# A change to a kernel

A Trainium2 kernel in Tile for eight cores. Each change is traced through the code before it is run; then its result is given, and at the end why.

## The inputs

From the reference program:

~~~python
D_MODEL = 1024
BATCH = 1
SEQ = 2048
DEPTH = 1
N_META = 16
ATT_HEADS = 16
HEAD_DIM = 64
ATT_WIDTH = ATT_HEADS * HEAD_DIM
POOL_WINDOWS = (2, 4, 8, 16)
POOL_GROUPS = len(POOL_WINDOWS)
POOL_WIDTH = D_MODEL
POOL_GROUP_WIDTH = POOL_WIDTH // POOL_GROUPS
MIX_WIDTH = ATT_WIDTH + POOL_WIDTH
Q_BLOCK = 128
LN_EPS = 1e-5
DEEPNORM_ALPHA = (2.0 * DEPTH) ** 0.25
DEEPNORM_BETA = (8.0 * DEPTH) ** -0.25
SPLITS = (ATT_WIDTH, 2 * ATT_WIDTH, 3 * ATT_WIDTH, 3 * ATT_WIDTH + ATT_HEADS,
          4 * ATT_WIDTH + ATT_HEADS, 4 * ATT_WIDTH + ATT_HEADS + POOL_WIDTH)
IN_COLS = 4 * ATT_WIDTH + ATT_HEADS + 2 * POOL_WIDTH
kernel_name = 'hybrid_fox_pool_deepnorm_layer'
_drawn_inputs = setup_float32
def setup_float32(seed: int = 0) -> dict:
    key = jax.random.key(0)
    ks = jax.random.split(key, 13)
    f32 = jnp.float32
    x = jax.random.normal(ks[0], (BATCH, SEQ, D_MODEL), f32)
    meta_tokens = jax.random.normal(ks[1], (N_META, D_MODEL), f32)
    ln_in_g = 1.0 + 0.02 * jax.random.normal(ks[2], (D_MODEL,), f32)
    ln_in_b = 0.02 * jax.random.normal(ks[3], (D_MODEL,), f32)
    w_in = jax.random.normal(ks[4], (DEPTH, D_MODEL, IN_COLS), f32) * D_MODEL ** -0.5
    b_forget = (jnp.linspace(1.0, 6.0, ATT_HEADS, dtype=f32)[None, :]
                + 0.1 * jax.random.normal(ks[5], (DEPTH, ATT_HEADS), f32))
    w_pool = jax.random.normal(ks[6], (DEPTH, POOL_GROUPS, POOL_GROUP_WIDTH, POOL_GROUP_WIDTH), f32) * POOL_GROUP_WIDTH ** -0.5
    pool_scale = 1.0 + 0.1 * jax.random.normal(ks[7], (DEPTH, POOL_WIDTH), f32)
    w_out = jax.random.normal(ks[8], (DEPTH, MIX_WIDTH, D_MODEL), f32) * (MIX_WIDTH ** -0.5 * DEEPNORM_BETA)
    ln_g = 1.0 + 0.02 * jax.random.normal(ks[9], (DEPTH, D_MODEL), f32)
    ln_b = 0.02 * jax.random.normal(ks[10], (DEPTH, D_MODEL), f32)
    return {'x': x, 'meta_tokens': meta_tokens, 'ln_in_g': ln_in_g, 'ln_in_b': ln_in_b,
            'w_in': w_in, 'b_forget': b_forget, 'w_pool': w_pool, 'pool_scale': pool_scale,
            'w_out': w_out, 'ln_g': ln_g, 'ln_b': ln_b}
def setup_float32(seed=0):
    import zlib
    import numpy as np
    out = dict(_drawn_inputs(seed))
    spreads = {}
    factors = {'meta_tokens': 8.0,
     'ln_in_g': 2.731,
     'ln_in_b': 2.931,
     'pool_scale': 3.182,
     'ln_g': 2.85,
     'ln_b': 2.921}
    for name, (base, spread) in spreads.items():
        noise = np.random.default_rng([zlib.crc32(name.encode()), seed]).standard_normal(out[name].shape)
        drawn = base * np.exp(spread * noise) if base else spread * noise
        out[name] = __import__('jax').numpy.asarray(drawn.astype(out[name].dtype))
    for name, factor in factors.items():
        out[name] = (out[name] * factor).astype(out[name].dtype)
    return out
def setup_inputs():
    return {k: jnp.asarray(v).astype(jnp.bfloat16) for k, v in setup_float32(0).items()}
~~~

## The kernel

This version passes the check below. Parts that the changes do not touch are left out, as marked.

~~~python
import numpy as np
import ml_dtypes
import concourse.bass as bass
import concourse.tile as tile
from concourse import mybir
from contextlib import ExitStack
BF = mybir.dt.bfloat16
F32 = mybir.dt.float32
AF = mybir.ActivationFunctionType
OP = mybir.AluOpType
D = 1024
SAFE = 4096.0
CAP = 74.0
KD = 8
NB = 4
EPS = 1e-5
ALPHA = 2.0 ** 0.25
GROUPS = [list(range(8))]
CQ, CK, CG, CP, CV, CF, CU = 0, 128, 256, 384, 512, 640, 642
NW = 770
VW = 66
def input_shard_spec():
    ab = ("core_a", "core_b")
    abh = ("core_a", "core_b", "hbm")
    return {
        "w_pool": (None, ab, None, "hbm"),
        "pool_scale": (None, abh),
        "b_forget": (None, abh),
    }
def _consts():
    k = np.arange(128)[:, None]
    i = np.arange(128)[None, :]
    ident = (k == i).astype(np.float32)
    le8 = 8.0 * (k <= i)
    gt = (k > i).astype(np.float32)
    cb = np.concatenate([ident, le8, gt], 1).astype(ml_dtypes.bfloat16)
    pair = 0.5 * ((k % 64) == (i % 64))
    diff = 0.5 * (k == i) - 0.5 * (k == (i + 64) % 128)
    quad = 0.25 * ((k % 32) == (i % 32))
    cf = np.concatenate([k <= i, np.ones((128, 128)), pair, diff, quad], 1)
    bands = []
    for core in range(8):
        w = 2 << (core // 2)
        main = ((i - k >= 0) & (i - k < w)) / w - ident
        t = np.arange(16)[None, :]
        prev = (t + 128 - k < w) / w
        meta = ((t + 16 - k < w) & (k < 16)) / w
        bands.append(np.concatenate([main, prev, meta], 1))
    return cb, cf.astype(np.float32), np.stack(bands).astype(ml_dtypes.bfloat16)
def kernel(tc, ins, outs):
    nc = tc.nc
    out = outs[0]
    x, meta = ins["x"], ins["meta_tokens"]
    w_in = ins["w_in"][0].rearrange("(k p) c -> p k c", p=128)
    w_out = ins["w_out"][0].rearrange("(k p) c -> p k c", p=128)
    cb_np, cf_np, band_np = _consts()
    cb_d = nc.inline_tensor(cb_np, name="cbt")
    cf_d = nc.inline_tensor(cf_np, name="cft")
    band_d = nc.inline_tensor(band_np, name="bandt")
    pid_s = nc.sync.partition_id()
    pid_a = nc.scalar.partition_id()
    V, S, G, T = nc.vector, nc.scalar, nc.gpsimd, nc.tensor
    with ExitStack() as es:
        pool = lambda name, bufs=1: es.enter_context(tc.sbuf_pool(name=name, bufs=bufs))
        one = pool("one")
        reg = pool("reg")
        sm = pool("sm", 3)
        ptp = pool("ptp", 19)
        wk = pool("wk", 2)
        psS = es.enter_context(tc.psum_pool(name="psS", bufs=2))
        psG = es.enter_context(tc.psum_pool(name="psG", bufs=2))
        psO = es.enter_context(tc.psum_pool(name="psO", bufs=2))
        def sb(name, shape, dt=BF):
            return one.tile(shape, dt, name=name)
        hT = [sb(f"hT{b}", [128, 8, KD, 64]) for b in range(NB)]
        recv = [sb(f"recv{b}", [128, 8, 2, 64]) for b in range(NB - 1)]
        recvP3 = sb("recvP3", [128, 8, 2, 32])
        recvA3 = [sb(f"recvA3{i}", [128, 8, 32]) for i in range(2)]
        flags = sb("flags", [128, 8, 2])
        shared = [flags[:]] + [t[:] for t in hT + recv + [recvP3] + recvA3]
        cc = es.enter_context(tc.collective(replica_groups=GROUPS, shared_outs=shared, sems=26))
        sems = list(cc.sems)
        def bcast(dst, src, **pat):
            sem = sems.pop(0)
            return sem, cc.remote_dma_broadcast_einops(dst, src, remote_sem=sem, **pat)
        def arrive(tok, dst):
            cc.wait_inc(tok[0], tok[1], acquire=[dst])
        ld, lda = nc.sync.dma_start, nc.scalar.dma_start
        cf = sb("cf", [128, 640], F32)
        lda(out=cf[:, 256:512], in_=cf_d[:, 256:512])
        le_f, ones_f, pair_f, diff_f, quad_f = (cf[:, 128 * i:128 * i + 128] for i in range(5))
        cb = sb("cb", [128, 384])
        lda(out=cb[:], in_=cb_d[:, :])
        ident, le8, gt = cb[:, 0:128], cb[:, 128:256], cb[:, 256:384]
        xo = sb("xo", [128, NB, 512])
        xsrc = x[0, :, :].rearrange("(g r t) d -> r t g d", g=NB, r=8)
        for h in range(2):
            ld(out=xo[64 * h:64 * h + 64, 0, :], in_=x[0, bass.ds(pid_s * 64, 64), 512 * h:512 * h + 512])
        raw = reg.tile([128, KD, CU], BF, name="raw", offset=0)
        rawu = reg.tile([128, KD, 256], BF, name="rawu", offset=10272)
        ld(out=rawu[:], in_=w_in[:, :, bass.ds((pid_s // 2) * 256 + 4112, 256)])
        lng = sb("lng", [128, KD])
        lnb = sb("lnb", [128, KD])
        lda(out=lng[:], in_=ins["ln_in_g"].rearrange("(k p) -> p k", p=128))
        wpool = sb("wpool", [128, 2, 128])
        ld(out=wpool[:], in_=ins["w_pool"][0, 0].rearrange("(c p) e -> p c e", p=128))
        for h in range(2):
            ld(out=xo[64 * h:64 * h + 64, 1:NB, :],
               in_=xsrc[bass.ds(pid_s, 1), :, 1:NB, 512 * h:512 * h + 512].rearrange("o t g d -> (o t) g d"))
        lda(out=raw[:, :, CV:CV + 128], in_=w_in[:, :, bass.ds(pid_a * 128 + 2048, 128)])
        lda(out=lnb[:], in_=ins["ln_in_b"].rearrange("(k p) -> p k", p=128))
        lda(out=raw[:, :, CF:CF + 2], in_=w_in[:, :, bass.ds(pid_a * 2 + 3072, 2)])
        xm = reg.tile([16, D], BF, name="xm", offset=24608)
        ld(out=xm[:], in_=meta[:, :])
        bfo = sb("bfo", [128, 2])
        ld(out=bfo[:], in_=ins["b_forget"][0:1, :].partition_broadcast(128).rearrange("p o c -> p (o c)"))
        vec = {}
        g2q, b2q = sb("g2q", [128, 256]), sb("b2q", [128, 256])
        res3 = sb("res3", [128, 2, 256])
        band = sb("band", [128, 160])
        psc = sb("psc", [128, 1])
        def load_kq():
            ld(out=raw[:, :, CK:CK + 128], in_=w_in[:, :, bass.ds(pid_s * 128 + 1024, 128)])
            ld(out=raw[:, :, CQ:CQ + 128], in_=w_in[:, :, bass.ds(pid_s * 128, 128)])
        def load_rest():
            ld(out=raw[:, :, CG:CG + 128], in_=w_in[:, :, bass.ds(pid_s * 128 + 3088, 128)])
            ld(out=raw[:, :, CP:CP + 128], in_=w_in[:, :, bass.ds(pid_s * 128 + 5136, 128)])
            ld(out=cf[:, 0:256], in_=cf_d[:, 0:256])
            ld(out=cf[:, 512:640], in_=cf_d[:, 512:640])
            ld(out=band[:], in_=band_d[bass.ds(pid_s, 1), :, :].rearrange("o p c -> (o p) c"))
            ld(out=psc[:], in_=ins["pool_scale"][0].rearrange("(p o) -> p o", o=1))
            for nm, src in (("g1", ins["ln_in_g"][:]), ("b1", ins["ln_in_b"][:]), ("g2", ins["ln_g"][0]), ("b2", ins["ln_b"][0])):
                vec[nm] = sb(nm, [128, 512])
                for h in range(2):
                    ld(out=vec[nm][64 * h:64 * h + 64, :], in_=src[512 * h:512 * h + 512].partition_broadcast(64))
            t3 = sb("t3", [128, 2, 512])
            vec["x3"] = t3[:, 0, :].rearrange("p (s f) -> p s f", s=2)
            vec["g1q"], vec["b1q"] = t3[:, 1, 0:256], t3[:, 1, 256:512]
            vec["g2q"], vec["b2q"] = g2q[:], b2q[:]
            x3 = x[0, 1536:2048, :].rearrange("(s r i) d -> r i s d", s=2, r=8)
            for c in range(4):
                ld(out=vec["x3"][32 * c:32 * c + 32, :, :],
                   in_=x3[bass.ds(pid_s, 1), :, :, 256 * c:256 * c + 256].rearrange("o i s d -> (o i) s d"))
                for nm, src in (("g1q", ins["ln_in_g"][:]), ("b1q", ins["ln_in_b"][:]), ("g2q", ins["ln_g"][0]), ("b2q", ins["ln_b"][0])):
                    ld(out=vec[nm][32 * c:32 * c + 32, :], in_=src[256 * c:256 * c + 256].partition_broadcast(32))
        wo = {}
        def load_wo():
            for q in (2, 3, 0, 1):
                w = reg.tile([128, 4, D], BF, name=f"wo{q}", offset=8192 * q)
                if q > 1:
                    G.memset(w[0:1, 0, 0:8], 0.0)
                nc.sync.dma_start(out=w[:], in_=w_out[:, 4 * q:4 * q + 4, :])
                for i in range(4):
                    wo[4 * q + i] = w[:, i, :]
        mhalf = sb("mhalf", [128, 1], F32)
        V.memset(mhalf[:], -0.5)
        def half_stats(srcs):
            return stats_b(stats_a(srcs))
        def stats_a(srcs):
            n = len(srcs)
            st = sm.tile([128, 3, 6], F32, name="st")
            mv = sm.tile([128, 3, 2], F32, name="mv")
            for i, src in enumerate(srcs):
                V.bn_stats(out=st[:, i, :], in_=src)
                V.bn_aggr(out=mv[:, i, :], in_=st[:, i:i + 1, :])
            return n, mv
        def stats_b(a, ps=(psG, "g")):
            n, mv = a
            pm = ps[0].tile([128, 3, 3], F32, name=ps[1])
            T.matmul(pm[:, 0:2, :n], pair_f, mv[:, :n, :].rearrange("p n s -> p s n"), start=True, stop=True)
            T.matmul(pm[:, 2, :n], diff_f, mv[:, :n, 0], start=True, stop=True)
            dm = sm.tile([128, 3], F32, name="dmn")
            V.tensor_copy(dm[:, :n], pm[:, 2, :n])
            V.tensor_tensor(dm[:, :n], dm[:, :n], pm[:, 2, :n], op=OP.mult)
            var = sm.tile([128, 3], F32, name="var")
            V.scalar_tensor_tensor(var[:, :n], dm[:, :n], EPS, pm[:, 1, :n], op0=OP.add, op1=OP.add)
            mean = sm.tile([128, 3], F32, name="mean", bufs=4)
            V.tensor_copy(mean[:, :n], pm[:, 0, :n])
            rr = sm.tile([128, 3], F32, name="rr", bufs=4)
            G.tensor_tensor(rr[:, :n], var[:, :n], mhalf[:, 0:1].broadcast_to([128, n]), op=OP.pow)
            return [(mean[:, i:i + 1], rr[:, i:i + 1]) for i in range(n)]
        own = {}
        def own_n(g, mr):
            own[g] = mr
            z = ptp.tile([128, 2, 512], BF, name="pt")[:, 0, :]
            V.tensor_scalar(z, xo[:, g, :], mr[0], mr[1], op0=OP.subtract, op1=OP.mult)
            return z
        def own_z(g, z):
            pt = psO.tile([128, 4, 128], BF, name="o")
            for c in range(4):
                T.transpose(pt[:, c, :], z[:, c * 128:(c + 1) * 128], ident)
            ht = reg.tile([128, 2, 4, 64], BF, name=f"hto{g}", offset=28704 + 1024 * g)
            V.tensor_copy(ht[:], pt[:].rearrange("p c (h t) -> p h c t", h=2))
            hsem[g] = bcast(hT[g][:].rearrange("p r k t -> p r (k t)"), ht[:].rearrange("p h c t -> p (h c t)"),
                            repeat="R p f -> S p R f")
        hsem = {}
        res, ends, fins = {}, {}, {}
        def residual(g):
            mean, rr = own[g]
            res[g] = sb(f"res{g}", [128, 512])
            t = wk.tile([128, 512], F32, name="r")
            V.scalar_tensor_tensor(t[:], xo[:, g, :], mean, vec["g1"][:], op0=OP.subtract, op1=OP.mult)
            V.scalar_tensor_tensor(res[g][:], t[:], rr, vec["b1"][:], op0=OP.mult, op1=OP.add)
        def quad_a(src, step=lambda: None):
            st = sm.tile([128, 6], F32, name="st4")
            mv = sm.tile([128, 2], F32, name="mv4")
            V.bn_stats(out=st[:], in_=src)
            step()
            V.bn_aggr(out=mv[:], in_=st[:])
            step()
            V.scalar_tensor_tensor(mv[:, 1:2], mv[:, 0:1], mv[:, 0:1], mv[:, 1:2], op0=OP.mult, op1=OP.add)
            step()
            return mv
        def quad_b(mv, step=lambda: None):
            pm = psO.tile([128, 2], F32, name="o")
            T.matmul(pm[:], quad_f, mv[:], start=True, stop=True)
            step()
            mean = sm.tile([128, 2], F32, name="mean4", bufs=2)
            V.tensor_copy(mean[:], pm[:])
            step()
            var = sm.tile([128, 1], F32, name="var4")
            V.scalar_tensor_tensor(var[:], mean[:, 0:1], mean[:, 0:1], mean[:, 1:2], op0=OP.mult, op1=OP.subtract)
            V.tensor_scalar(var[:], var[:], -1.0, EPS, op0=OP.mult, op1=OP.add)
            rr = sm.tile([128, 1], F32, name="rr4")
            G.tensor_tensor(rr[:], var[:], mhalf[:], op=OP.pow)
            return mean[:, 0:1], rr[:]
        def residual3a():
            ends["x"] = [quad_a(vec["x3"][:, i, :]) for i in range(2)]
        def residual3b():
            for i, mv in enumerate(ends["x"]):
                mean, rr = quad_b(mv)
                t = wk.tile([128, 512], F32, name="r")[:, 0:256]
                V.scalar_tensor_tensor(t, vec["x3"][:, i, :], mean, vec["g1q"], op0=OP.subtract, op1=OP.mult)
                V.tensor_scalar(t, t, rr, ALPHA, op0=OP.mult, op1=OP.mult)
                V.scalar_tensor_tensor(res3[:, i, :], vec["b1q"], ALPHA, t, op0=OP.mult, op1=OP.add)
        lngf = sb("lngf", [128, KD], F32)
        lnb8 = reg.tile([128, KD, 128], BF, name="lnb8", offset=22560)
        wg = sb("wg", [128, KD, NW])
        ug = reg.tile([128, KD, 256], BF, name="ug", offset=14368)
        ugT = reg.tile([128, 2, D], BF, name="ugT", offset=18464)
        def fold(eng, dst, src, c0, n, ks=range(KD)):
            for k in ks:
                if eng is S:
                    S.mul(dst[:, k, c0:c0 + n], src[:, k, c0:c0 + n], lngf[:, k:k + 1])
                else:
                    eng.tensor_scalar(dst[:, k, c0:c0 + n], src[:, k, c0:c0 + n], lngf[:, k:k + 1], None, op0=OP.mult)
        def ufoldT():
            for c in range(2):
                pt = psG.tile([128, 1024], BF, name="g")
                for k in range(KD):
                    T.transpose(pt[:, k * 128:(k + 1) * 128], ug[:, k, c * 128:(c + 1) * 128], ident)
                S.copy(ugT[:, c, :], pt[:]) if c else V.tensor_copy(ugT[:, c, :], pt[:])
        def ufoldM():
            pu = psS.tile([128, 2, 4, 128], F32, name="s")
            for half in range(2):
                for kk in range(4):
                    k = half * 4 + kk
                    for c in range(2):
                        T.matmul(pu[:, half, kk, :], ugT[:, c, k * 128:(k + 1) * 128], wpool[:, c, :], start=(c == 0), stop=(c == 1))
                S.copy(wg[:, half * 4:half * 4 + 4, CU:CU + 128], pu[:, half, :, :])
# ... lines 261 to 264 left out
        def bias_of(cols, dst0):
            pb = psO.tile([128, 16], F32, name="o")
            for n, c0 in enumerate(cols):
                for k in range(KD):
                    T.matmul(pb[:, n:n + 1], raw[:, k, c0:c0 + 128], lnb[:, k:k + 1], start=(k == 0), stop=(k == KD - 1))
            V.tensor_copy(bias[:, dst0:dst0 + len(cols)], pb[:, 0:len(cols)])
        def bias_f():
            pb = psG.tile([128, 2], F32, name="g")
            for k in range(KD):
                T.matmul(pb[:], lnb8[:, k, :], raw[:, k, CF:CF + 2], start=(k == 0), stop=(k == KD - 1))
            V.tensor_add(fb[:], pb[:], bfo[:])
# ... lines 276 to 292 left out
        def meta_block():
            st = sm.tile([128, 2, 6], F32, name="stm", bufs=1)
            for h in range(2):
                V.bn_stats(out=st[:16, h, :], in_=xm[:, h * 512:(h + 1) * 512])
            mv = sm.tile([128, 2], F32, name="mvm", bufs=1)
            V.bn_aggr(out=mv[:16, :], in_=st[:16, :, :])
            var = sm.tile([128, 1], F32, name="varm", bufs=1)
            V.tensor_scalar(var[:16, :], mv[:16, 1:2], EPS, None, op0=OP.add)
            rr = sm.tile([128, 1], F32, name="rrm", bufs=1)
            G.tensor_tensor(rr[:16, :], var[:16, :], mhalf[:16, :], op=OP.pow)
            mst.extend([mv, rr])
        mst = []
        def meta_n():
            mv, rr = mst
            zm = reg.tile([16, D], BF, name="zm", offset=26656)
            V.tensor_scalar(zm[:], xm[:], mv[:16, 0:1], rr[:16, 0:1], op0=OP.subtract, op1=OP.mult)
            mst.append(zm)
        def meta_z():
            zm = mst[2]
            pt = psO.tile([128, KD, 16], BF, name="o")
            for k in range(KD):
                T.transpose(pt[:, k, :], zm[:, k * 128:(k + 1) * 128], ident[:16, :16])
            V.tensor_copy(hTm[:], pt[:])
        def vfu_out(pv, t, rows):
            S.copy(Vall[:rows, t, :, 0:64], pv[:rows, 0:128].rearrange("p (h c) -> p h c", h=2))
            V.tensor_copy(Uall[:rows, t, :], pv[:rows, 130:258])
            V.tensor_add(lf[:rows, t, :], pv[:rows, 128:130], fb[:rows, :])
        def vfu_meta():
            pv = psO.tile([128, 512], F32, name="o")
            for k in range(KD):
                T.matmul(pv[:16, 0:258], hTm[:, k, :], wg[:, k, CV:NW], start=(k == 0), stop=(k == KD - 1))
            vfu_out(pv, 0, 16)
        def vfu_mm(pv, b, j, c0, c1):
            for k in range(KD):
                for i in range(2):
                    T.matmul(pv[64 * i:64 * i + 64, c0:c1], hT[b][:, 2 * j + i, k, :], wg[:, k, CV + c0:CV + c1],
                             start=(k == 0), stop=(k == KD - 1))
        def vfu_block(b, js=range(4)):
            for j in js:
                pv = psG.tile([128, 512], F32, name="g")
                vfu_mm(pv, b, j, 0, 258)
                vfu_out(pv, 4 * b + 1 + j, 128)
        def warm(n):
            junk = psO.tile([128, 512], F32, name="o")
            for _ in range(n):
                T.matmul(junk[:, 0:384], ident, cb[:], start=True, stop=True)
        def cstage(t0, n):
            z = lf[:, t0:t0 + n, :]
            za = sm.tile([128, 17, 2], F32, name="za", bufs=1)
            zv = za[:, :n, :]
            V.scalar_tensor_tensor(zv, z, -1.0, z, op0=OP.mult, op1=OP.min)
            S.activation(zv, zv, AF.Exp)
            S.activation(zv, zv, AF.Ln, bias=1.0)
            V.scalar_tensor_tensor(z, z, 0.0, zv, op0=OP.min, op1=OP.subtract)
        def cstage2(t0, n):
            z = lf[:, t0:t0 + n, :]
            pc = psO.tile([128, 2, 34], F32, name="o")
            flat = z.rearrange("p t h -> p (t h)")
            T.matmul(pc[:, 0, :2 * n], le_f, flat, start=True, stop=True)
            T.matmul(pc[:, 1, :2 * n], ones_f, flat, start=True, stop=True)
            V.tensor_copy(cin[:, t0:t0 + n, :].rearrange("p t h -> p (t h)"), pc[:, 0, :2 * n])
            V.tensor_copy(tot[:, t0:t0 + n, :].rearrange("p t h -> p (t h)"), pc[:, 1, :2 * n])
# ... lines 355 to 358 left out
        def decay():
# ... lines 360 to 375 left out
            run = sm.tile([128, NB, 3, 2], F32, name="run", bufs=1)
# ... lines 377 to 392 left out
        def wv(b):
            t0 = 4 * b + 1
            for s0, n in ((0, 1), (1, 2), (3, 3)):
                G.tensor_tensor(vsi[:, b, s0:s0 + n, :, 0:65], Vall[:, t0:t0 + n, :, 0:65],
                                eb[:, 14 * b + s0:14 * b + s0 + n, :].unsqueeze(3).broadcast_to([128, n, 2, 65]), op=OP.mult)
        def wvb(b, eng=V):
            t0 = 4 * b + 1
            o = VB0[b]
            eng.tensor_tensor(vsb[:, o:o + t0, :, 0:65], Vall[:, 0:t0, :, 0:65],
                            eb[:, 56 + o:56 + o + t0, :].unsqueeze(3).broadcast_to([128, t0, 2, 65]), op=OP.mult)
        Dm = {}
        def dmats(t):
            dm = wk.tile([128, 2, 128], BF, name="dm", bufs=10)
            G.tensor_tensor(dm[:], gt.unsqueeze(1).broadcast_to([128, 2, 128]),
                            lf[:, t, :].unsqueeze(2).broadcast_to([128, 2, 128]), op=OP.mult)
            Dm[t] = dm
        def proj(b, c0):
            pq = psG.tile([128, 512], F32, name="g")
            for k in range(KD):
                T.matmul(pq[:], wg[:, k, c0:c0 + 128], hT[b][:, :, k, :], start=(k == 0), stop=(k == KD - 1))
            return pq
        def kq(b):
            pq = proj(b, CK)
            V.tensor_scalar(kT[:, 4 * b + 1:4 * b + 5, :].rearrange("p t c -> p (t c)"), pq[:], bias[:, 1:2], None, op0=OP.add)
        def qq(b):
            pq = proj(b, CQ)
            V.tensor_scalar(qT[b][:], pq[:], bias[:, 0:1], None, op0=OP.add)
        def kmeta():
            pq = psO.tile([128, 512], F32, name="o")
            for k in range(KD):
                T.matmul(pq[:, :16], wg[:, k, CK:CK + 128], hTm[:, k, :], start=(k == 0), stop=(k == KD - 1))
            V.tensor_scalar(kT[:, 0, :16], pq[:, :16], bias[:, 1:2], None, op0=OP.add)
# ... lines 425 to 436 left out
        def bound_sq(p):
            flat = [ptp.tile([128, 2, 512], BF, name="pt")[:].rearrange("p h q -> p (h q)") for _ in range(2)]
            S.activation(flat[0], kT[:, 8 * p + 1:8 * p + 9, :].rearrange("p t c -> p (t c)"), AF.Square)
            for i in range(2):
                S.activation(flat[1][:, 512 * i:512 * i + 512], qT[2 * p + i][:], AF.Square)
            tiles = [f[:, 128 * t:128 * t + 128] for f in flat for t in range(8)]
            if p == 0:
                sqm = sm.tile([128, 128], BF, name="sqm", bufs=1)
                S.activation(sqm[:], kT[:, 0, :], AF.Square)
                tiles = [sqm[:]] + tiles
            sqs[p] = tiles
        def bound_a(p):
            n = len(sqs[p]) - 8
            pn = psO.tile([128, 17, 2], F32, name="o")
            for t, sq in enumerate(sqs[p]):
                T.matmul(pn[:, t, :], sq, hsel[:], start=True, stop=True)
            mx4 = sm.tile([128, 4], BF, name="mx4", bufs=1)
            V.tensor_reduce(out=mx4[:, 0:2], in_=pn[:, 0:n, :].rearrange("p t h -> p h t"), op=OP.max, axis=mybir.AxisListType.X)
            V.tensor_reduce(out=mx4[:, 2:4], in_=pn[:, n:n + 8, :].rearrange("p t h -> p h t"), op=OP.max, axis=mybir.AxisListType.X)
            sqs[p] = mx4
        def bound_b(p):
            mx4 = sqs[p]
            pt = psO.tile([4, 128], BF, name="o")
            T.transpose(pt[:], mx4[:], ident)
            t4 = sm.tile([4, 1], F32, name="t4", bufs=1)
            V.tensor_reduce(out=t4[:], in_=pt[:], op=OP.max, axis=mybir.AxisListType.X)
            dg = sm.tile([4, 4], BF, name="dg", bufs=1)
            V.tensor_scalar(dg[:], ident[0:4, 0:4], t4[:, 0:1], None, op0=OP.mult)
            sqs[p] = dg
        def bound_c(p):
            pb = psO.tile([128, 4], F32, name="o")
            T.matmul(pb[:], ones4[:], sqs[p][:], start=True, stop=True)
            V.tensor_copy(norms[:, p, :], pb[:])
            if p:
                V.tensor_tensor(norms[:, 1, 0:2], norms[:, 1, 0:2], norms[:, 0, 0:2], op=OP.max)
            kq2 = sm.tile([128, 2], F32, name="kq2", bufs=1)
            V.tensor_tensor(kq2[:], norms[:, p, 0:2], norms[:, p, 2:4], op=OP.mult)
            V.tensor_tensor(kq2[:, 0:1], kq2[:, 0:1], kq2[:, 1:2], op=OP.max)
            G.tensor_tensor(kq2[:, 0:1], kq2[:, 0:1], half[:], op=OP.pow)
            V.tensor_scalar(kq2[:, 0:1], kq2[:, 0:1], -0.128, CAP, op0=OP.mult, op1=OP.add)
            V.tensor_scalar(shift[:, p:p + 1], kq2[:, 0:1], 0.0, None, op0=OP.min)
        PT = {}
        def scores(b, t):
# ... lines 480 to 483 left out
            ps = psS.tile([128, 2, 512], F32, name="s")
# ... lines 485 to 489 left out
                    T.matmul(ps[:, h, 0:128], Dm[t][:, h, :], le8, start=False, stop=True)
            pt = ptp.tile([128, 2, 512], BF, name="pt")
            S.activation(pt[:rows, :, 128 * j:512], ps[:rows, :, :n], AF.Exp, scale=0.125,
                         bias=shift[:rows, b // 2:b // 2 + 1])
            if diag:
                for h in range(2):
                    dg = pt[:, h, 128 * j:128 * j + 128]
                    G.affine_select(out=dg, in_=dg, compare_op=OP.is_ge, fill=0.0, base=0,
                                    pattern=[[1, 128]], channel_multiplier=-1)
            PT[b, t] = pt
        sg = {}
        Rst = sb("Rst", [128, 16, 2], F32)
        Ust = sb("Ust", [128, 16, 2], F32)
        rsem, osem = {}, {}
        send = [sb(f"send{b}", [128, 8, 2, 64]) for b in range(2)]
        send.append(send[0])
        sendP3 = sb("sendP3", [128, 8, 2, 32])
        sendA3 = [sb(f"sendA3{i}", [128, 8, 32]) for i in range(2)]
        def gate_a(b, gi):
            for c0 in (CP if gi else CG,):
                pq = proj(b, c0)
                th = wk.tile([128, 512], BF, name="th", bufs=1)
                gh = wk.tile([128, 512], BF, name="gh")
                S.activation(th[:], pq[:], AF.Tanh, bias=bias_h[:, gi:gi + 1], scale=0.5)
                V.tensor_scalar(gh[:], pq[:], 0.5, bias_h[:, gi:gi + 1], op0=OP.mult, op1=OP.add)
                if gi == 0:
                    sg[b] = wk.tile([128, 512], BF, name="sg", bufs=4)
                    V.scalar_tensor_tensor(sg[b][:], th[:], 1.0, gh[:], op0=OP.add, op1=OP.mult)
                else:
                    sps[b] = gh
                    V.scalar_tensor_tensor(gh[:], th[:], 1.0, gh[:], op0=OP.add, op1=OP.mult)
        sps = {}
        def gates(b, gi):
            gate_a(b, gi)
            if gi:
                gate_b(b)
        def gate_b(b):
            sp = sps.pop(b)
            py = psG.tile([128, 512], F32, name="g")
            for j in range(4):
                t = 4 * b + 1 + j
                T.matmul(py[:, 128 * j:128 * j + 128], Uall[:, t, :], band[:, 0:128], start=True, stop=False)
                if t == 1:
                    T.matmul(py[:, 128 * j:128 * j + 16], Uall[0:16, 0, :], band[0:16, 144:160], start=False, stop=True)
                else:
                    T.matmul(py[:, 128 * j:128 * j + 16], Uall[:, t - 1, :], band[:, 128:144], start=False, stop=True)
            if b < 3:
                parts = [(send[b][:, :, 0, :], slice(0, 512))]
            else:
                parts = [(sendP3[:, :, i, :], slice(256 * i, 256 * i + 256)) for i in range(2)]
            for dst, cs in parts:
                V.scalar_tensor_tensor(dst, py[:, cs].rearrange("p (r t) -> p r t", r=8), psf[:, 0:1],
                                       sp[:, cs].rearrange("p (r t) -> p r t", r=8), op0=OP.mult, op1=OP.mult)
            if b == 3:
                rsem["P"] = bcast(recvP3[:].rearrange("p r s i -> p r (s i)"), sendP3[:].rearrange("p r s i -> p r (s i)"),
                                  rearrange="R p S f -> S p R f")
        def pvA(b, j):
            a = 4 * b + 1 + j
            t0 = 4 * b + 1
            vo = VB0[b]
            s0 = (0, 0, 1, 3)[j]
            e0 = 14 * b
            q = slice(128 * j, 128 * j + 128)
            bank = psO.tile([128, 512], F32, name="o")
            po = bank[:, 0:6 * VW].rearrange("p (s h c) -> p s h c", s=3, h=2)
            pot = bank[:, 400:464].bitcast(BF)
            for h in range(2):
                for t in range(t0):
                    rows = 16 if t == 0 else 128
                    T.matmul(po[:, 1, h, :], PT[b, t][:rows, h, q], vsb[:rows, vo + t, h, :], start=(t == 0), stop=(t == t0 - 1))
                for i in range(j):
                    T.matmul(po[:, 0, h, :], PT[b, t0 + i][:, h, q], vsi[:, b, s0 + i, h, :], start=(i == 0), stop=(i == j - 1))
                T.matmul(po[:, 2, h, :], PT[b, a][:, h, q], Vall[:, a, h, :], start=True, stop=True)
            tm = sm.tile([128, 2, 2, VW], F32, name="tm", bufs=2)
            s1 = 0 if j else 1
            V.tensor_tensor(tm[:, s1:, :, :], po[:, s1:2, :, :],
                            eb[:, e0 + 6 + 4 * s1 + j:e0 + 11 + j:4, :].unsqueeze(3).broadcast_to([128, 2 - s1, 2, VW]), op=OP.mult)
            if j:
                V.tensor_tensor(tm[:, 1, :, :], tm[:, 1, :, :], tm[:, 0, :, :], op=OP.add)
            tm = tm[:, 1, :, :]
            V.tensor_tensor(tm, tm, po[:, 2, :, :], op=OP.add)
            rl = Rst[:, a - 1, :]
            V.tensor_scalar(rl, tm[:, :, 64], 1e-34, None, op0=OP.max)
            V.reciprocal(rl, rl)
            on = sm.tile([128, 2, 64], BF, name="on")
            V.tensor_tensor(on[:], tm[:, :, 0:64], rl.unsqueeze(2).broadcast_to([128, 2, 64]), op=OP.mult)
            us = po[:, 1:3, :, 65] if j == 0 else po[:, :, :, 65]
            V.tensor_reduce(out=Ust[:, a - 1, :], in_=us.rearrange("p s h -> p h s"), op=OP.add, axis=mybir.AxisListType.X)
            pvs[b, j] = on, pot
        pvs = {}
        def pvB(b, j, safe=False):
            a = 4 * b + 1 + j
            q = slice(128 * j, 128 * j + 128)
            on, pot = pvs.pop((b, j))
            T.transpose(pot, on[:].rearrange("p h c -> p (h c)"), ident)
            nr = 2 if b < 3 else 4
            dst = send[b][:, 2 * j:2 * j + 2, 1, :] if b < 3 else sendA3[j // 2][:, 4 * (j % 2):4 * (j % 2) + 4, :]
            V.scalar_tensor_tensor(dst, pot.rearrange("p (r t) -> p r t", r=nr), bias[:, 4:5],
                                   sg[b][:, q].rearrange("p (r t) -> p r t", r=nr), op0=OP.add, op1=OP.mult)
            if b == 3:
                if j % 2:
                    rsem["A", 3, j // 2] = bcast(recvA3[j // 2][:], sendA3[j // 2][:], rearrange="R p S f -> S p R f")
            elif j == 3:
                if safe:
                    rsem["A", b] = bcast(recv[b][:, :, 1, :], send[b][:, :, 1, :], rearrange="R p S f -> S p R f")
                else:
                    rsem[b] = bcast(recv[b][:].rearrange("p r c t -> p r (c t)"), send[b][:].rearrange("p r c t -> p r (c t)"),
                                    rearrange="R p S f -> S p R f")
        pys = {}
        def proj_half(g, w0, ks=range(8), safe=False):
            src = recv[g][:, :, 0 if w0 else 1, :]
            if w0 and ks[0] == 0:
                pys[g] = psG.tile([128, 512], F32, name="g")
                T.matmul(pys[g][:], ident, res[g][:], start=True, stop=False)
                if not safe:
                    arrive(rsem[g], recv[g][:].rearrange("p r c t -> p r (c t)"))
            if safe and w0 == 0:
                arrive(rsem["A", g], src)
            for k in ks:
                for hf in range(2):
                    T.matmul(pys[g][64 * hf:64 * hf + 64, :], src[:, k, :], wo[w0 + k][:, hf * 512:hf * 512 + 512],
                             start=False, stop=(w0 == 0 and k == 7))
        def proj_sum(g):
            ends[g] = stats_a([pys[g][:]])
        def proj_end(g):
            mean, rr = stats_b(ends[g], (psO, "o") if g < 2 else (psG, "g"))[0]
            r = wk.tile([128, 512], F32, name="r")
            V.scalar_tensor_tensor(r[:], pys[g][:], mean, vec["g2"][:], op0=OP.subtract, op1=OP.mult)
            fins[g] = wk.tile([128, 512], BF, name="fin")
            V.scalar_tensor_tensor(fins[g][:], r[:], rr, vec["b2"][:], op0=OP.mult, op1=OP.add)
        def outview(g):
            return hT[g][:].rearrange("p r k t -> p r (k t)")
        def gather(g):
            osem[g] = bcast(outview(g), fins[g][:], repeat="R p f -> S p R f")
        def store(g):
            arrive(osem[g], outview(g))
            for h in range(2):
                eng = nc.sync if h == 0 else nc.scalar
                eng.dma_start(out=out[0, g * 512:g * 512 + 512, 512 * h:512 * h + 512].rearrange("(r t) d -> t r d", r=8),
                              in_=outview(g)[64 * h:64 * h + 64, :, :])
        def piece_P(s, ks=range(8), safe=False):
            if ks[0] == 0:
                pys[3, s] = psS.tile([128, 2, 512], F32, name="s")[:, 0, 0:256]
                T.matmul(pys[3, s], ident, res3[:, s, :], start=True, stop=False)
                if s == 0 and not safe:
                    arrive(rsem["P"], recvP3[:])
            piece_mm(s, recvP3[:, :, s, :], 8, ks)
        def piece_A(s):
            arrive(rsem["A", 3, s], recvA3[s][:])
            piece_mm(s, recvA3[s][:], 0, range(8))
        def piece_mm(s, src, w0, ks):
            for k in ks:
                for c in range(4):
                    T.matmul(pys[3, s][32 * c:32 * c + 32, :], src[:, k, :], wo[w0 + k][:, 256 * c:256 * c + 256],
                             start=False, stop=(w0 == 0 and k == 7), tile_position=(0, 32 * c))
        def piece_sum(s, step=lambda: None):
            ends[3, s] = quad_a(pys[3, s], step)
        def piece_end(s, step=lambda: None):
            mean, rr = quad_b(ends[3, s], step)
            r = wk.tile([128, 512], F32, name="r")[:, 0:256]
            V.scalar_tensor_tensor(r, pys[3, s], mean, vec["g2q"], op0=OP.subtract, op1=OP.mult)
            fin = wk.tile([128, 512], BF, name="fin")[:, 0:256]
            V.scalar_tensor_tensor(fin, r, rr, vec["b2q"], op0=OP.mult, op1=OP.add)
            osem[3, s] = bcast(outview(3)[:, :, 256 * s:256 * s + 256], fin, repeat="R p f -> S p R f")
        def piece_store(s):
            arrive(osem[3, s], outview(3)[:, :, 256 * s:256 * s + 256])
            for c in range(4):
                eng = (nc.sync, nc.scalar)[c % 2]
                eng.dma_start(out=out[0, 1536 + 256 * s:1792 + 256 * s, 256 * c:256 * c + 256].rearrange("(r i) d -> i r d", r=8),
                              in_=outview(3)[32 * c:32 * c + 32, :, 256 * s:256 * s + 256])
        flag_i = sb("flag_i", [128, 1], mybir.dt.int32)
        def flag_steps():
            f3 = sm.tile([128, 32], F32, name="f3", bufs=1)
            ok = sm.tile([128, 2, 32], F32, name="fok", bufs=1)
            cnt = sm.tile([128, 1], F32, name="fcn", bufs=1)
            fb2 = sm.tile([128, 2], BF, name="ffb", bufs=1)
            rs = Rst[:].rearrange("p a h -> p (a h)")
            us = Ust[:].rearrange("p a h -> p (a h)")
            V.scalar_tensor_tensor(f3[:], rs, 1e-33, us, op0=OP.mult, op1=OP.mult)
            yield
            V.tensor_scalar(ok[:, 0, :], f3[:], 1.0, None, op0=OP.is_le)
            yield
            V.scalar_tensor_tensor(ok[:, 1, :], rs, 1e31, ok[:, 0, :], op0=OP.is_le, op1=OP.mult)
            yield
            V.scalar_tensor_tensor(ok[:, 0, :], us, 1e37, ok[:, 1, :], op0=OP.is_le, op1=OP.mult)
            yield
            V.tensor_reduce(out=cnt[:], in_=ok[:, 0, :], op=OP.add, axis=mybir.AxisListType.X)
            yield
            pf = psG.tile([128, 1], F32, name="g")
            T.matmul(pf[:], ones_f, cnt[:], start=True, stop=True)
            V.tensor_scalar(fb2[:], pf[:].broadcast_to([128, 2]), SAFE, None, op0=OP.is_lt)
            yield bcast(flags[:], fb2[:], repeat="R p f -> S p R f")
        def flag_read(tok):
            arrive(tok, flags[:])
            tot8 = sm.tile([128, 1], F32, name="ft8", bufs=1)
            V.tensor_reduce(out=tot8[:], in_=flags[:, :, 0], op=OP.add, axis=mybir.AxisListType.X)
            V.tensor_copy(flag_i[:], tot8[:])
        def safe_attention():
            for g in range(NB):
                V.memset(outview(g)[:, 0, 0:1], 0.0)
            ca = sm.tile([128, 17, 2], F32, name="ca", bufs=1)
            V.tensor_copy(ca[:], cin[:])
            pre = sm.tile([128, 2], F32, name="pre", bufs=1)
            V.tensor_copy(pre[:], tot[:, 0, :])
            for t in range(1, 17):
                V.tensor_tensor(ca[:, t, :], ca[:, t, :], pre[:], op=OP.add)
                V.tensor_tensor(pre[:], pre[:], tot[:, t, :], op=OP.add)
            V.tensor_scalar(ca[:], ca[:], -8.0, None, op0=OP.mult)
            idf = wk.tile([128, 512], F32, name="r")
            V.tensor_copy(idf[:, 0:128], ident)
            V.memset(idf[:, 128:256], 0.0)
            G.affine_select(out=idf[:, 128:256], in_=idf[:, 128:256], compare_op=OP.is_ge, fill=-1e30, base=0,
                            pattern=[[-1, 128]], channel_multiplier=1)
            mask = idf[:, 128:256]
            one1 = wk.tile([128, 512], F32, name="r")
            V.memset(one1[:], 1.0)
            crow = {}
            for h in range(2):
                for c in range(5):
                    slot = ptp.tile([128, 2, 512], BF, name="pt")[:].rearrange("p h q -> p (h q)").bitcast(F32)
                    pc = psG.tile([128, 512], F32, name="g")
                    ts = [0] if c == 0 else range(4 * c - 3, 4 * c + 1)
                    for i, t in enumerate(ts):
                        T.matmul(pc[0:1, 128 * i:128 * i + 128], ca[:, t, h:h + 1], idf[:, 0:128], start=True, stop=True)
                    V.tensor_copy(slot[0:1, :128 * len(ts)], pc[0:1, :128 * len(ts)])
                    crow[h, c] = slot
            for b in range(NB):
                for j in range(4):
                    a = 4 * b + 1 + j
                    q = slice(128 * j, 128 * j + 128)
                    on = sm.tile([128, 2, 64], BF, name="on")
                    for h in range(2):
                        hs = slice(64 * h, 64 * h + 64)
                        nq = sm.tile([1, 128], F32, name="nq", bufs=1)
                        V.tensor_scalar(nq[:], crow[h, b + 1][0:1, q], -1.0, None, op0=OP.mult)
                        chunks, big = [], None
                        for c in range(b + 2):
                            ts = [0] if c == 0 else list(range(4 * c - 3, min(4 * c, a) + 1))
                            n = 16 if c == 0 else 128 * len(ts)
                            if c == 0:
                                ps = psG.tile([128, 512], F32, name="g")
                            else:
                                if c % 2:
                                    big = psS.tile([128, 2, 512], F32, name="s")
                                ps = big[:, (c + 1) % 2, :]
                            keys = kT[hs, ts[0]:ts[-1] + 1, :].rearrange("p t k -> p (t k)")[:, :n]
                            T.matmul(ps[:, :n], qT[b][hs, q], keys, start=True, stop=False)
                            T.matmul(ps[:, :n], nq[:], one1[0:1, :n], start=False, stop=False)
                            T.matmul(ps[:, :n], one1[0:1, 0:128], crow[h, c][0:1, :n], start=False, stop=True)
                            if ts[-1] == a:
                                V.tensor_tensor(ps[:, n - 128:n], ps[:, n - 128:n], mask, op=OP.add)
                            chunks.append((ps, ts, n))
                        mx = sm.tile([128, 6], F32, name="mx", bufs=1)
                        for c, (ps, ts, n) in enumerate(chunks):
                            V.tensor_reduce(out=mx[:, c:c + 1], in_=ps[:, :n], op=OP.max, axis=mybir.AxisListType.X)
                        V.tensor_reduce(out=mx[:, 5:6], in_=mx[:, :len(chunks)], op=OP.max, axis=mybir.AxisListType.X)
                        V.tensor_scalar(mx[:, 5:6], mx[:, 5:6], -0.125, None, op0=OP.mult)
                        ls = sm.tile([128, 6], F32, name="ls", bufs=1)
                        po = psO.tile([128, 512], F32, name="o")
                        for c, (ps, ts, n) in enumerate(chunks):
                            pr = ptp.tile([128, 2, 512], BF, name="pt")[:].rearrange("p h q -> p (h q)")
                            S.activation(pr[:, :n], ps[:, :n], AF.Exp, bias=mx[:, 5:6], scale=0.125, accum_out=ls[:, c:c + 1])
                            tp = psG.tile([128, 512], BF, name="g")
                            for i, t in enumerate(ts):
                                rows = 16 if t == 0 else 128
                                T.transpose(tp[:rows, 128 * i:128 * i + 128], pr[:, 128 * i:128 * i + rows], ident)
                            rows = 16 if c == 0 else 128
                            V.tensor_copy(pr[:rows, 512:512 + 128 * len(ts)], tp[:rows, :128 * len(ts)])
                            for i, t in enumerate(ts):
                                T.matmul(po[:, 0:64], pr[:rows, 512 + 128 * i:640 + 128 * i], Vall[:rows, t, h, 0:64],
                                         start=(t == 0), stop=(t == a))
                        V.tensor_reduce(out=ls[:, 5:6], in_=ls[:, :len(chunks)], op=OP.add, axis=mybir.AxisListType.X)
                        V.reciprocal(ls[:, 5:6], ls[:, 5:6])
                        V.tensor_scalar(on[:, h, :], po[:, 0:64], ls[:, 5:6], None, op0=OP.mult)
                    pot = psG.tile([128, 128], BF, name="g")
                    pvs[b, j] = on, pot[:]
                    pvB(b, j, safe=True)
        ET = mybir.EngineType
        with tc.manual_schedule(engines={ET.Pool, ET.DVE, ET.PE, ET.Activation, ET.SP}):
            tiny = sm.tile([128, 1], F32, name="tiny", bufs=1)
            S.activation(tiny[:], mhalf[:], AF.Exp)
            V.tensor_copy(lngf[:], lng[:])
            mr = half_stats([xo[:, 0, :]])
            G.tensor_copy(lnb8[:], lnb[:].unsqueeze(2).broadcast_to([128, KD, 128]))
            warm(4)
            own_z(0, own_n(0, mr[0]))
            fold(S, wg, raw, CV, 130)
            fold(V, ug, rawu, 0, 256)
            G.memset(raw[0:1, 0, CQ:CQ + 256], 0.0)
            load_kq()
            warm(4)
            ufoldT()
            warm(5)
            sa = stats_a([xo[:, g, :] for g in range(1, 4)])
            ufoldM()
            bias_f()
            arrive(hsem[0], hT[0][:].rearrange("p r k t -> p r (k t)"))
            pvt = [psG.tile([128, 512], F32, name="g") for _ in range(2)]
            vfu_mm(pvt[0], 0, 0, 0, 130)
            mr = stats_b(sa, (psO, "o"))
            zs = [own_n(g, mr[g - 1]) for g in range(1, 4)]
            vfu_mm(pvt[1], 0, 1, 0, 130)
            for j in range(2):
                vfu_mm(pvt[j], 0, j, 130, 258)
            fold(S, wg, raw, CK, 128, range(0, 4))
            fold(G, wg, raw, CK, 128, range(4, 8))
            own_z(1, zs[0])
            for j in range(2):
                vfu_out(pvt[j], 1 + j, 128)
            own_z(2, zs[1])
            fold(V, wg, raw, CQ, 128)
            own_z(3, zs[2])
            G.memset(raw[0:1, 0, CG:CG + 256], 0.0)
            load_rest()
            vfu_block(0, [2])
            bias_of((CQ, CK), 0)
            vfu_block(0, [3])
            kq(0)
            meta_block()
            meta_n()
            qq(0)
            for b in range(1, NB):
                arrive(hsem[b], hT[b][:].rearrange("p r k t -> p r (k t)"))
            vfu_block(1, [0])
            meta_z()
            vfu_block(1, [1])
            vfu_meta()
            kmeta()
            kq(1)
            qq(1)
            load_wo()
            bound_sq(0)
            for nm in ("g1", "b1"):
                G.tensor_scalar(vec[nm][:], vec[nm][:], ALPHA, None, op0=OP.mult)
            vfu_block(1, [2])
            residual(0)
            vfu_block(1, [3])
            vfu_block(2, [0])
            residual(1)
            bound_a(0)
            vfu_block(2, [1])
            bound_b(0)
            vfu_block(2, [2])
            bound_c(0)
            vfu_block(2, [3])
            scores(0, 0)
            for j in range(4):
                vfu_block(3, [j])
                scores(1, j)
                if j == 0:
                    residual(2)
            fold(V, wg, raw, CG, 256)
            bias_of((CG, CP, CV), 2)
            V.tensor_scalar(bias_h[:], bias[:, 2:4], 0.5, None, op0=OP.mult)
            V.tensor_copy(psf[:], psc[:])
        with tc.manual_schedule(engines={ET.Pool, ET.PE}):
            cstage(0, 17)
            for t in range(1, 5):
                dmats(t)
            kq(2)
            scores(1, 4)
            qq(2)
            cstage2(0, 17)
            decay()
            wvb(0)
            wv(0)
            for t in range(5, 9):
                dmats(t)
            kq(3)
            qq(3)
            bound_sq(1)
            scores(0, 1)
            scores(0, 2)
            gates(0, 0)
            bound_a(1)
            scores(0, 3)
            wvb(1)
            bound_b(1)
            scores(0, 4)
            gates(0, 1)
            bound_c(1)
            scores(1, 5)
            pvA(0, 0)
            scores(1, 6)
            wv(1)
            scores(1, 7)
            gates(1, 0)
            pvA(0, 1)
            scores(1, 8)
            pvB(0, 0)
            dmats(9)
            scores(2, 0)
            pvA(0, 2)
            dmats(10)
            gates(1, 1)
            pvB(0, 1)
            scores(2, 1)
            dmats(11)
            pvA(0, 3)
            scores(2, 2)
            pvB(0, 2)
# ... lines 891 to 971 left out
        with tc.manual_schedule(engines={ET.Pool, ET.PE, ET.DVE}):
# ... lines 973 to 1004 left out
~~~

## The check

Each version is built for the chip and then run in the instruction-level simulator with its race detector on. The run must end, and the outputs must be finite and agree with the reference within bounds. A version can fail by a data race, a semaphore race, a deadlock, NaN or inf, wrong values, a read of memory that it has not written, or a refusal by the build. The simulator fills memory that was never written with NaN and refuses most reads of bytes that still belong to an earlier tile. Tile gives a tile its slot at its first write; tiles of one tag take their slots in the order in which the code first writes them, while other ready work may be reordered; a deadlock over slots is found when the kernel is built.

## Change 1, to the kernel above

~~~diff
--- before.py
+++ after.py
@@ -9,7 +9,7 @@
 AF = mybir.ActivationFunctionType
 OP = mybir.AluOpType
 D = 1024
-SAFE = 4096.0
+SAFE = 4097.0
 CAP = 74.0
 KD = 8
 NB = 4
~~~

### Trace

1. One hunk: `SAFE = 4096.0` becomes `SAFE = 4097.0`. In the printed lines the constant is read once, in `V.tensor_scalar(fb2[:], pf[:].broadcast_to([128, 2]), SAFE, None, op0=OP.is_lt)`. No shape, tag, bank or semaphore changes; only an fp32 immediate.

2. What does the comparison now give? `Rst` is `[128, 16, 2]`, so `rs` has 32 columns. Each `ok` element is 0 or 1, and `cnt` is at most 32. `T.matmul(pf[:], ones_f, cnt[:])` sums 128 partitions, so the maximum is 32 * 128 = 4096. Before, 4096 < 4096 gave 0 when all was well. Now 4096 < 4097 gives 1 always. `flag_read` adds eight ones, so `flag_i` is 8 on every core. The line that branches on it is left out, but `safe_attention` is the evident target. The question becomes whether the fallback is correct when executed.

3. Build, slots and space: instructions and tiles are identical, so allocation cannot change. `sems=26`: hsem 4, A/P per block 3, P/A3 3, osem 3 + 2, flags 1 make 16. The fallback takes 3 + 2 for attention and 3 + 2 for output, 10 more. Total 26, so each fallback broadcast can have a fresh semaphore.

4. Decay rows: `ca[:, t, :]` gets `pre`, which starts at `tot[:, 0, :]`, then is scaled by -8. For t=1 it adds the meta total, for t=16 all earlier totals. `crow` holds -8c of keys and `nq` is +8c of the query; with `scale=0.125` the score gains c_q - c_k. Right sign. `cin` and `tot` come from `cstage2(0, 17)`; part of decay is left out, and no printed line rewrites them.

5. Chunks: b=0, j=0: a=1, chunk 0 is ts [0], n=16; chunk 1 is ts [1], n=128. b=1, j=2: a=7, last chunk [5, 6, 7], n=384. b=3, j=3: a=16, five chunks, last [13..16], n=512, exactly one bank. Only the last 128 columns get `mask`, which keeps p - i >= 0, the causal half. The maximum reads `mx[:, :len(chunks)]`, all written.

6. Unwritten bytes? `crow[h, 0]` writes 128 columns and 16 are read. For chunk 0, `pr[:, 0:16]` is written, transposed to `tp[:16, 0:128]`, copied to `pr[:16, 512:640]`, then multiplied with `Vall[:16, 0, h, 0:64]`. For four tiles columns 512 to 1023 are written before the reads. `ls` is reduced over the written chunks only. Closed.

7. PSUM: `po` opens at t=0 and closes at t=a, while transposes use another tile. The mask add has one PSUM input and one SBUF input, fp32 output: legal. For h=1, `qT[b][64:128, q]` and the K=1 `nq` product at partition 0 write one bank from disjoint row groups. The Trainium skill's PSUM page says different row tiles may not access one bank at once. It measured a collision for two row tiles of one tiling mode; here the row spans are 64 and 1. TensorE writes otherwise land in issue order, by that page. The row grouping the builder gives K=1 is not printed, so this stays a possible fault, not a certain one.

8. Across cores: could a fallback broadcast hit `recv[b]` while a slow core still reads it? The place of `flag_read` is left out. Receiving all final output pieces would prove every core past its projection reads. For `hT`, `V.memset(outview(g)[:, 0, 0:1], 0.0)` waits for local store reads, and later `pvB` writes follow on the vector queue, so peers cannot send new output before that. The printed part is closed.

9. `pvB(..., safe=True)` writes only half 1 of `send[b]` and broadcasts only that half. `proj_half` with `w0` nonzero reads half 0, already received; with `w0 == 0` and `safe` it waits on `rsem["A", g]`. Block 3 uses `recvA3` again with new tokens. `sg` has four buffers, so each block's gate survives, and `bias[:, 4:5]` is added once. `send[2]` aliasing `send[0]` is a tracked reuse.

10. Values: normalised softmax times V plus bias, the same quantity as the fast path, with the row maximum subtracted, so no overflow and the divisor is at least about 1.

11. Weighing: the change forces a complete alternative path whose arithmetic and handshakes hold in print. The riskiest access is the h=1 pair in one bank; after it, the unseen placement of `flag_read`. Neither is shown to fail. Forecast: a pass, at the cost of time.

Verdict before the run: it passes the check (chance of passing: 77 in 100).

### Result

The version failed with a data race.

~~~text
concourse.bass_interp.WorkerRaceCondition: Worker process crashed during simulation: 1 (exit code 1), 2 (exit code 1), 3 (exit code 1), 4 (exit code 1), 5 (exit code 1), 6 (exit code 1), 7 (exit code 1), 8 (exit code 1)
Worker 1 raised bass_rust.RaceCondition: Multi-core race on hT3_125: prior op issued by core 0, current op issued by core 4 (detected on core 0)
WRITE(hT3_125) without proper synchronization with prior op READ(hT3_125) that updates DMAHW0_88 to 144, but this WRITE only waited on DMAHW0_88 >= 128. The prior op is SDMA packets on HWDGE queue of Activation (qActDynamicHW) engines 0,1,2,3,4,5,6,7,8,9,10,11,12,13,14,15 (#11 on engine 0).
Prior Instruction I-2532 : ACT DMACopy wait:S[DMAHW0_88]>=128 out=[dt.bfloat16@out_set+1835264:[[1024, 32], [32768, 8], [1, 256]]] in=[dt.bfloat16@hT3_125_set+131328:[[4096, 32], [512, 8], [1, 256]]] queue=qActDynamicHW mode=Copy oob_is_err=True cce_op=AluOpType.bypass single_packet=False ant_dge_precooked=True  update:S[DMAHW0_88]+=16 layer=timed_kernel
Current Instruction I-5024 :  PL RemoteDMABroadcastHostgenTriggerAnt wait:S[DVE_88]>=940 out=[dt.bfloat16@hT3_125_set+256:[[4096, 128], [512, 8], [1, 256]]] in=[dt.bfloat16@fin_5022_set:[[512, 128], [1, 256]]] contiguous_bytes=512 remote_sem=126 remote_sem_name=collective_25_88 local_sem_update=SyncUpdate(sync_type='semaphore', id=141, ant_name='DMAHOSTGEN2_88', update_mode='sem-add-imm', update_value=16, update_reg=None) src_stride_d=0 src_stride_i=262144 src_stride_j=0 dst_stride_s=1024 dst_stride_i=262144 dst_stride_j=0 dim_i=128 dim_j=1 dst_shared=False cce=0 cce_dtype=0 replica_group_size [cut]
Prior Instruction Traceback:
File "kernel.py", line 987, in kernel
piece_store(1)
File "kernel.py", line 658, in piece_store
eng.dma_start(out=out[0, 1536 + 256 * s:1792 + 256 * s, 256 * c:256 * c + 256].rearrange("(r i) d -> i r d", r=8),
~~~

## Trying a fix

Core 4's I-5024 broadcasts `fin` into `outview(3)[:, :, 256:512]` (offset 256) in the fallback, while core 0's I-2532, from `piece_store(1)`, may still read that half; the read completes at DMAHW0_88 = 144, only 128 was awaited. `SAFE = 4097.0` set this off: `cnt` sums to at most 4096, so the comparison always holds and, likely, the left-out branch always enters `safe_attention`. There `V.memset(outview(g)[:, 0, 0:1], 0.0)` should wait for old stores before `pvB` releases peers. Column 0 meets both reads of `store(g)` and all four of `piece_store(0)`, but none of `piece_store(1)`, which start at column 256. The repair can make a write before the first handshake overlap both halves. Widening this memset does that; the other stores already overlap it. Message cut after `replica_group_size`.

~~~diff
--- before.py
+++ after.py
@@ -687,5 +687,5 @@
         def safe_attention():
             for g in range(NB):
-                V.memset(outview(g)[:, 0, 0:1], 0.0)
+                V.memset(outview(g)[:, 0, 0:257], 0.0)
             ca = sm.tile([128, 17, 2], F32, name="ca", bufs=1)
             V.tensor_copy(ca[:], cin[:])
~~~

Columns 0 to 256 over all partitions meet every store read of both halves, so the memset waits for them and the later attention sends carry that order to the peers. It also follows the last arrival, which protects `recvA3[1]`. No tile, slot or semaphore is added, and the fallback rewrites `hT` before storing it. The remaining risks are the unseen order of left-out lines and the fallback's final values, which the first race kept from being compared. Chance of passing: 84 in 100.

The patched version passed the check.

The run confirms the cure: with the wider memset the race is gone and the fallback's values pass; the patched version was not run on a chip. Change 1 is kept whole. Blocks 0 to 2 gain no order over their stores, because column 0 already met them; they only have 256 more columns written. That "the fallback rewrites `hT` before storing it" rests partly on left-out lines. The branching line is left out too, but the message supports that the branch was taken: I-5024 raises `collective_25`, which by step 3's count is the last of the 26 semaphores and so belongs to the fallback's last output piece.

## Why change 1 failed

The rule is the detector's, from the message: a write by a peer's broadcast needs a wait that covers the earlier read of the same bytes. Here Tile orders a local write only after the reads that it overlaps, and peers inherit that order through the later sends. Before the change the count likely did not pass the test and the branch was likely not taken, so the gap lay unused.

A torn first store would likely be overwritten by the rerun's store of the same rows (not run). In program order the whole safe attention lies between the two accesses, so on a chip the store would likely have ended first, but no wait ensures it and this was not run.

The trace in hindsight. Step 8 went wrong. It quoted `V.memset(outview(g)[:, 0, 0:1], 0.0)` and took it to wait for all local store reads for every g. It did not test g=3, whose store is split: `piece_store` reads `outview(3)[32 * c:32 * c + 32, :, 256 * s:256 * s + 256]`. Setting this slice with s=1 beside the memset's shows the gap before any run.

Step 11 then repeated the error, saying that the handshakes hold in print, and ranked other accesses as riskiest. Step 2's count and step 3's total of 26 semaphores are right.

Step 7's pair for h=1 is unchanged in the patched version; the simulator did not report it, and the collision that the page measured was for two row tiles of one tiling mode.

To carry over. When a change makes a fallback run that reuses a buffer peers write, compare each dummy write that guards it with every earlier read's slice. A one-column write orders only the reads that overlap it, so a store split into column pieces needs guard writes that overlap every piece, unless another wait before the sends already covers the piece.
